# A change to a kernel

A Trainium2 kernel in Tile. Each change is traced through the code before it is run; then its result is given, and at the end why.

## The inputs

From the reference program:

~~~python
D_MODEL = 1024
BATCH = 1
SEQ = 1024
DEPTH = 1
CHUNK = 64
Q_BLOCK = 128
GMLP_BLOCK = 128
A_GROUPS = 4
A_GDIM = 64
A_WIDTH = A_GROUPS * A_GDIM
B_HEADS = 4
B_QK_DIM = 64
B_V_DIM = 2 * B_QK_DIM
B_WIDTH = B_HEADS * B_V_DIM
C_HEADS = 4
C_HEAD_DIM = 64
C_WIDTH = C_HEADS * C_HEAD_DIM
IDX_HEADS = 8
IDX_DIM = 32
TOPK_MAX = 256
MIX_WIDTH = A_WIDTH + B_WIDTH + C_WIDTH
FFN_HIDDEN = -(-8 * D_MODEL // (3 * 256)) * 256
OFF_A_U = 0
OFF_A_V = OFF_A_U + A_WIDTH
OFF_B_Q = OFF_A_V + A_WIDTH
OFF_B_K = OFF_B_Q + B_HEADS * 2 * B_QK_DIM
OFF_B_V = OFF_B_K + B_HEADS * 2 * B_QK_DIM
OFF_C_Q = OFF_B_V + B_WIDTH
OFF_C_K = OFF_C_Q + C_WIDTH
OFF_C_V = OFF_C_K + C_WIDTH
OFF_I_Q = OFF_C_V + C_WIDTH
OFF_I_K = OFF_I_Q + IDX_HEADS * IDX_DIM
OFF_I_W = OFF_I_K + IDX_DIM
IN_WIDTH = OFF_I_W + IDX_HEADS
DEEPNORM_ALPHA = (2 * DEPTH) ** 0.25
DEEPNORM_BETA = (8 * DEPTH) ** -0.25
LN_EPS = 1e-5
MIX_WIDTH_2 = D_MODEL
SB_WIDTH = D_MODEL // 2
SB_HEADS = 8
N_MOD = 6
EPS = 1e-6
def setup_inputs(seed=0):
    out = dict(first_inputs(seed))
    for name, value in second_inputs(seed + 1).items():
        if name != "x":
            out[name + "_2"] = value
    return out
def setup_inputs(seed=0):
    import zlib
    import numpy as np
    out = dict(_drawn_inputs(seed))
    spreads = {}
    factors = {'gmlp_b_s': 3.491,
     'gmlp_ln_g': 7.781,
     'gmlp_ln_b': 33.21,
     'lam_q1': 161.04,
     'lam_k2': 161.362,
     'diff_subln_g': 3.305,
     'ln2_b': 2.735,
     'b_cond_2': 3.582,
     'lam_k1': 3.887}
    for name, (base, spread) in spreads.items():
        noise = np.random.default_rng([zlib.crc32(name.encode()), seed]).standard_normal(out[name].shape)
        drawn = base * np.exp(spread * noise) if base else spread * noise
        out[name] = jnp.asarray(drawn.astype(out[name].dtype))
    for name, factor in factors.items():
        out[name] = (out[name] * factor).astype(out[name].dtype)
    return out
~~~

## The kernel

This version passes the check below. Parts that the changes do not touch are left out, as marked.

~~~python
import math
from itertools import chain
from contextlib import ExitStack
import concourse.bass as bass
import concourse.tile as tile
from concourse import mybir
from concourse._compat import with_exitstack
F32 = mybir.dt.float32
F32R = mybir.dt.float32r
BF16 = mybir.dt.bfloat16
F16 = mybir.dt.float16
I32 = mybir.dt.int32
U32 = mybir.dt.uint32
AF = mybir.ActivationFunctionType
OP = mybir.AluOpType
AX = mybir.AxisListType
PSUM = bass.MemoryType.PSUM
DRAM = bass.MemoryType.DRAM
S = 1024
D = 1024
P = 128
NB = S // P
KT = D // P
# ... lines 24 to 27 left out
LAM_INIT = 0.8 - 0.6 * math.exp(-0.3 * 0)
LN_EPS = 1e-5
RMS_EPS = 1e-6
BIG = 1.0e30
FMAX = 3.0e38
@with_exitstack
def two_blocks(ctx: ExitStack, tc: tile.TileContext, a, dbg=None):
    nc = tc.nc
    V, A, T, G, DMA = nc.vector, nc.scalar, nc.tensor, nc.gpsimd, nc.sync
    dbg = dbg or {}
    cst = ctx.enter_context(tc.tile_pool(name="cst", bufs=1))
    strm = ctx.enter_context(tc.tile_pool(name="strm", bufs=1))
    sml = ctx.enter_context(tc.tile_pool(name="sml", bufs=4))
    ps = ctx.enter_context(tc.tile_pool(name="ps", bufs=2, space=PSUM))
    dr = ctx.enter_context(tc.tile_pool(name="dr", bufs=1, space=DRAM))
    def pool(name, side="left"):
# ... lines 44 to 49 stand in the diff
        t = cst.tile(shape, dtype, name=name)
        DMA.dma_start(t, a[name] if src is None else src)
        return t
    def ps_mm(n, name="pmm"):
        t = ps.tile([P, 512], F32, tag="mm", name=name)
        return t[:, :n]
    def ps_tr():
        return ps.tile([P, 4, P], F32, tag="tr", name="ptr")
    def ps_lg():
        return ps.tile([P, 2, 512], F32, tag="lg", name="plg")
    def soon():
        return tc.high_priority(offset=4000)
    def split(hi, lo, src, hi_eng="act", lo_eng="dve"):
        if hi_eng == "act":
            A.copy(hi, src)
        else:
            V.tensor_copy(hi, src)
        eng = V if lo_eng == "dve" else G
        eng.tensor_tensor(lo, src, hi.bitcast(F32), op=OP.subtract)
    def load_split(src, shape, hi_eng="act", lo_eng="dve", alloc=slot):
        r = slot("raw", shape, F32, "raw")
        DMA.dma_start(r, src)
        h = alloc("w", shape, F32R, "wh")
        l = alloc("w", shape, F32R, "wl")
        with soon():
            split(h, l, r, hi_eng, lo_eng)
        return h, l
    def mm3(out, lh, ll, rh, rl, start, stop):
        T.matmul(out, lh, rh, start=start, stop=False)
        T.matmul(out, lh, rl, start=False, stop=False)
        T.matmul(out, ll, rh, start=False, stop=stop)
    def rsqrt(v, n):
        y = sml.tile([P, n], F32, tag=f"rs{n}", name="rs_y")
        t = sml.tile([P, n], F32, tag=f"rt{n}", name="rs_t")
        V.tensor_single_scalar(t.bitcast(I32), v.bitcast(I32), 1, op=OP.logical_shift_right)
        V.tensor_scalar(y.bitcast(I32), t.bitcast(I32), -1.0, 1597463007.0, op0=OP.mult, op1=OP.add)
        V.tensor_single_scalar(v, v, -0.5, op=OP.mult)
        for _ in range(3):
            if n == 1:
                V.scalar_tensor_tensor(t, y, v, y, op0=OP.mult, op1=OP.mult)
            else:
                V.tensor_tensor(t, y, y, op=OP.mult)
                V.tensor_tensor(t, t, v, op=OP.mult)
            V.scalar_tensor_tensor(y, t, 1.5, y, op0=OP.add, op1=OP.mult)
        return y
    def row(t, src):
        DMA.dma_start(t, src.partition_broadcast(P))
        return t
    p1, p1_done = pool("p1")
    xpool, x_done = pool("xpool", "right")
    xh, xl = [], []
    def load_x(k):
        r = slot("raw", [P, S], F32, "raw_x")
        DMA.dma_start(r, a["xT"][:, k, :])
        h = xpool.tile([P, S], F32R, name=f"xh{k}")
        l = xpool.tile([P, S], F32R, name=f"xl{k}")
        split(h, l, r)
        xh.append(h)
        xl.append(l)
    U0N = 296
    wu0 = []
    for i, (k0, nk) in enumerate(((0, 3), (3, 3), (6, 2))):
        h, l = load_split(a["wu0"][:, k0:k0 + nk, :], [P, nk, U0N], hi_eng="dve", lo_eng="pool")
        wu0.append((h, l, k0, nk))
        for k in range(k0, k0 + nk):
            load_x(k)
    ident = const("ident", [P, P])
    dist = p1.tile([P, S], F32, name="dist")
    DMA.dma_start(dist, a["dist"])
    qscale = p1.tile([P, 6], F32, name="qscale")
    DMA.dma_start(qscale, a["qscale"])
    def x_at(lo, k, t, n):
        return (xl if lo else xh)[k][:, t:t + n]
    def gemm_tm(wt, tb, n, at=x_at):
        o = ps_mm(n)
        for h, l, k0, nk in wt:
            for j in range(nk):
                k = k0 + j
                T.matmul(o, at(0, k, tb * P, P), h[:, j, :], start=(k == 0), stop=False)
                T.matmul(o, at(0, k, tb * P, P), l[:, j, :], start=False, stop=False)
                T.matmul(o, at(1, k, tb * P, P), h[:, j, :], start=False, stop=(k == KT - 1))
        return o
    def load_tm(src, lo_eng="pool"):
        out = []
        for k0 in (0, 4):
            h, l = load_split(src[:, k0:k0 + 4, :], [P, 4, 256], lo_eng=lo_eng)
            out.append((h, l, k0, 4))
        return out
    def gemm_fm(wt, th, at=x_at):
        h, l = wt
        o = ps_mm(512)
        for k in range(KT):
            mm3(o, h[:, k, :], l[:, k, :], at(0, k, th * 512, 512), at(1, k, th * 512, 512), k == 0, k == KT - 1)
        return o
    qk_d = [[dr.tile([P, S], F32, name=f"qkd{u}_{i}") for i in range(4)] for u in range(6)]
    bv_d = dr.tile([P, NB, 512], F32, name="bv_d")
    cv_d = dr.tile([P, NB, 256], F32, name="cv_d")
    mix_d = dr.tile([P, NB, D], F32, name="mix_d")
    GT = dict(tag="g", bufs=6)
    kp = p1.tile([P, S], F32R, name="kp", **GT)
    iw = p1.tile([P, NB, 8], F32, name="iw")
    def u0_out(tb, o):
        cv = xpool.tile([P, 256], F32, tag="cv", bufs=1, name="cv")
        A.copy(cv, o[:, 0:256])
        DMA.dma_start(cv_d[:, tb, :], cv)
        V.tensor_single_scalar(iw[:, tb, :], o[:, 256:264], 1.0 / 16.0, op=OP.mult)
        ka = xpool.tile([P, 4, 32], F32R, tag="ka", bufs=1, name="ka")
        kin = o[:, 264:296]
        kb = kin[:, None, :].to_broadcast([P, 2, 32])
        A.copy(ka[:, 0::2, :], kb)
        V.tensor_tensor(ka[:, 1::2, :], kb, ka[:, 0::2, :].bitcast(F32), op=OP.subtract)
        pt = ps_tr()
        T.transpose(pt[:, 0, :], ka.rearrange("p a b -> p (a b)").bitcast(F32), ident)
        A.copy(kp[:, tb * P:(tb + 1) * P], pt[:, 0, :])
    lgs = [ps_lg(), ps_lg()]
    first = [ps_mm(U0N), ps_mm(U0N)] + [lgs[i // 2][:, i % 2, :U0N] for i in range(4)]
    for h, l, k0, nk in wu0:
        for j in range(nk):
            k = k0 + j
            for tb, o in enumerate(first):
                tsl = slice(tb * P, (tb + 1) * P)
                T.matmul(o, xh[k][:, tsl], h[:, j, :], start=(k == 0), stop=False)
                T.matmul(o, xh[k][:, tsl], l[:, j, :], start=False, stop=False)
                T.matmul(o, xl[k][:, tsl], h[:, j, :], start=False, stop=(k == KT - 1))
    for tb, o in enumerate(first):
        u0_out(tb, o)
    for tb in range(len(first), NB):
        u0_out(tb, gemm_tm(wu0, tb, U0N))
    wiq = load_tm(a["wiq"], lo_eng="dve")
    xi_t = p1.tile([P, 4224], F32, name="xi")
    xi = {}
    off = 0
    for blk in range(2, NB):
        L = (blk + 1) * P
        xi[blk] = xi_t[:, off:off + L]
        off += L
    def key_chunks(L):
# ... lines 187 to 217 stand in the diff
    class TopkSet:
        def __init__(self, blks, on_act):
            self.blks, self.on_act, self.n = blks, on_act, len(blks)
            t = lambda nm, dt: p1.tile([P, self.n], dt, name=f"{nm}_{blks[0]}")
            self.cand, self.nxt, self.miss = t("cand", I32), t("nxt", I32), t("miss", I32)
            self.cnt, self.neg, self.lim = t("cnt", F32), t("neg", F32), t("lim", F32)
            self.junk = tie if on_act else junk_d
            if on_act:
                self.lo, self.hi, self.keep = t("lo", I32), t("hi", I32), t("keep", F32)
        def count_dve(self, i, thr, op):
            L = (self.blks[i] + 1) * P
            V.tensor_scalar(self.junk[:, :L], xi[self.blks[i]], thr, None, op0=op, op1=OP.add,
                            accum_out=self.cnt[:, i:i + 1])
        def init(self):
            for i in range(self.n):
                self.count_dve(i, 0.0, OP.is_ge)
                L = (self.blks[i] + 1) * P
                G.memset(self.lim[:, i:i + 1], float(2 * TOPK - L if self.on_act else TOPK))
            V.tensor_single_scalar(self.neg, self.cnt, float(TOPK), op=OP.is_lt)
            V.memset(self.cand, -(1 << 30) if self.on_act else 1 << 30)
            V.memset(self.nxt, (1 << 30) - 1 if self.on_act else -1 - (1 << 30))
            V.copy_predicated(self.cand, self.neg.bitcast(U32), self.nxt)
        def bit(self, bit):
            if bit:
                V.tensor_single_scalar(self.nxt, self.cand, 1 << (bit - 1), op=OP.bitwise_xor)
            else:
                V.tensor_copy(self.nxt, self.cand)
            for i in range(self.n):
                c = self.cand.bitcast(F32)[:, i:i + 1]
                if self.on_act:
                    L = (self.blks[i] + 1) * P
                    A.activation(junk_a[:, :L], xi[self.blks[i]], AF.Sign, bias=c, accum_out=self.cnt[:, i:i + 1])
                else:
                    self.count_dve(i, c, OP.is_ge)
            V.tensor_tensor(self.miss, self.cnt, self.lim, op=OP.is_lt)
            V.scalar_tensor_tensor(self.cand, self.miss, bit, self.nxt, op0=OP.logical_shift_left, op1=OP.bitwise_xor)
        def settle(self):
            if not self.on_act:
                return
            st, nxt, lo, hi, neg = self.cand, self.nxt, self.lo, self.hi, self.neg
            V.tensor_single_scalar(st, st, -2 ** 31, op=OP.bitwise_xor)
            V.tensor_scalar(neg, neg, -2.0, 1.0, op0=OP.mult, op1=OP.add)
            V.tensor_single_scalar(lo, st, 0xFFFF, op=OP.bitwise_and)
            V.tensor_single_scalar(hi, st, -65536, op=OP.bitwise_and)
            V.tensor_tensor(nxt, lo, neg, op=OP.add)
            V.tensor_single_scalar(lo, nxt, 0xFFFF, op=OP.bitwise_and)
            V.tensor_tensor(nxt, nxt, lo, op=OP.subtract)
            V.tensor_tensor(hi, hi, nxt, op=OP.add)
            V.tensor_tensor(hi, hi, lo, op=OP.bitwise_or)
            for i in range(self.n):
                self.count_dve(i, hi.bitcast(F32)[:, i:i + 1], OP.is_ge)
            V.tensor_single_scalar(self.keep, self.cnt, float(TOPK), op=OP.is_ge)
            V.copy_predicated(st, self.keep.bitcast(U32), hi)
        def mask(self):
            thr, cnt = self.cand.bitcast(F32), self.cnt
            for i, blk in enumerate(self.blks):
                L = (blk + 1) * P
                x = xi[blk]
                gt, eq = junk_d[:, :L], tie[:, :L]
                V.tensor_scalar(gt, x, thr[:, i:i + 1], None, op0=OP.is_gt, op1=OP.add, accum_out=cnt[:, i:i + 1])
                V.tensor_scalar(cnt[:, i:i + 1], cnt[:, i:i + 1], -1.0, float(TOPK), op0=OP.mult, op1=OP.add)
                V.tensor_single_scalar(x, x, thr[:, i:i + 1], op=OP.is_equal)
                V.tensor_tensor_scan(eq, x, x, 0.0, op0=OP.add, op1=OP.bypass)
# ... lines 281 to 335 stand in the diff
            t = pl.tile([P, S], F32R, tag="qk", bufs=bufs, name=f"qk{n}")
            DMA.dma_start(t.bitcast(F32)[0:64, :], src[i0][s * 64:(s + 1) * 64, :])
            DMA.dma_start(t.bitcast(F32)[64:128, :], src[i1][s * 64:(s + 1) * 64, :])
            out.append(t)
        return out
    def logits(qk, i, mask=None):
        q2h, q2l, k2 = qk
        L = (i + 1) * P
        nch, n = key_chunks(L)
        pl = ps_lg()
        isl = slice(i * P, L)
        for j, q in enumerate((q2h, q2l)):
            for c in range(nch):
                last = j == 1 and not (mask and c == nch - 1)
                T.matmul(pl[:, c, :n], q[:, isl], k2[:, c * n:(c + 1) * n], start=(j == 0), stop=last)
        if mask:
            e = L - (nch - 1) * n
            T.matmul(pl[:, nch - 1, e - P:e], mask[0], mask[1], start=False, stop=True)
        return pl[:, :nch, :L // nch], nch
    def expo(qk, i, bias, slope):
        L = (i + 1) * P
        pl, nch = logits(qk, i)
        e = p1.tile([P, S], F32, name="e", **GT)
        mn = sml.tile([P, 1], F32, tag="mn", name="mn", bufs=8)
        l = sml.tile([P, 1], F32, tag="l", name="l", bufs=8)
        V.tensor_tensor_reduce(chunked(e[:, :L], nch), pl, chunked(bias[:, :L], nch), -slope, FMAX, OP.add, OP.min, mn)
        A.activation(e[:, :L], e[:, :L], AF.Exp, scale=-1.0, bias=mn, accum_out=l)
        return e, l
    evn = [0]
    def probs_v(e, i, vt, nd, act_of, po=None):
        pt = e.rearrange("p (b t) -> p b t", t=P)
        for q in range(0, i + 1, 4):
            n = min(4, i + 1 - q)
            tr = ps_tr()
            for j in range(n):
                T.transpose(tr[:, j, :], pt[:, q + j, :], ident)
            evn[0] += 1
            if evn[0] % act_of[1] < act_of[0]:
                A.copy(pt[:, q:q + n, :], tr[:, :n, :])
            else:
                V.tensor_copy(pt[:, q:q + n, :], tr[:, :n, :])
        po = ps_tr()[:, 0, :nd] if po is None else po(nd)
# ... lines 378 to 428 stand in the diff
        DMA.dma_start(wsT, a["wsT"])
        G.memset(wsT[64:128, :, 0:64], 0.0)
        bs = const("bs", [P, 4])
        lng, lnb = gc[:, 512:768], gc[:, 768:1024]
        row(lng, a["gmlp_ln_g"])
        row(lnb, a["gmlp_ln_b"])
        vn_d = dr.tile([P, NB, 256], F32, name="vn_d")
        for q in range(4):
            vg = xpool.tile([P, 2, 256], F32, tag="stg", bufs=4, name="vg")
            for t in range(2):
                o = gemm_tm(wv, q * 2 + t, 256)
                with soon():
                    A.activation(vg[:, t, :], o, AF.Gelu_apprx_tanh)
            v3 = vg.rearrange("p t (g c) -> p (t g) c", c=64)
            mu = sml.tile([P, 8], F32, tag="mu", name="mu")
            V.reduce_sum(mu, v3, axis=AX.X)
            V.tensor_single_scalar(mu, mu, 1.0 / 64.0, op=OP.mult)
            V.tensor_tensor(v3, v3, mu[:, :, None].to_broadcast([P, 8, 64]), op=OP.subtract)
            sq = xpool.tile([P, 8, 64], F32, tag="stg", bufs=4, name="sqv")
            A.activation(sq, v3, AF.Square)
            va = sml.tile([P, 8], F32, tag="va", name="va")
            V.reduce_sum(va, sq, axis=AX.X)
            V.tensor_scalar(va, va, 1.0 / 64.0, LN_EPS, op0=OP.mult, op1=OP.add)
            rs = rsqrt(va, 8)
            V.tensor_tensor(v3, v3, rs[:, :, None].to_broadcast([P, 8, 64]), op=OP.mult)
# ... lines 454 to 459 stand in the diff
            DMA.dma_start(vg, vn_d[:, q * 2:q * 2 + 2, :])
            ug = xpool.tile([P, 2, 256], F32, tag="stg", bufs=4, name="ug")
            for t in range(2):
                o = gemm_tm(wu, q * 2 + t, 256)
                with soon():
                    A.activation(ug[:, t, :], o, AF.Gelu_apprx_tanh)
            for g in range(4):
                o = ps_mm(P)
                T.matmul(o, wsT[:, g, :], vg[:, :, g * 64:(g + 1) * 64], start=True, stop=True)
                ugg = ug[:, :, g * 64:(g + 1) * 64]
# ... lines 470 to 494 stand in the diff
    def acc_tile(name):
        return accp.tile([P, D], F32, tag="acc", bufs=8, name=name)
    class Act:
        def __init__(self, pl, name):
            self.pl, self.name, self.t = pl, name, {}
        def half(self, th):
            if th not in self.t:
                self.t[th] = [self.pl.tile([P, KT, 512], F32R, tag="act", bufs=4, name=f"{self.name}{th}{p}")
                              for p in "hl"]
            return self.t[th]
        def __call__(self, lo, k, t, n):
            return self.t[t // 512][lo][:, k, t % 512:t % 512 + n]
        def put(self, x, tb):
            hi, lo = self.half(tb // 4)
            ts = slice(tb % 4 * P, (tb % 4 + 1) * P)
            for q in (0, 4):
                tr = ps_tr()
                for j in range(4):
                    T.transpose(tr[:, j, :], x[:, (q + j) * P:(q + j + 1) * P], ident)
                A.copy(hi[:, q:q + 4, ts], tr)
                V.tensor_tensor(lo[:, q:q + 4, ts], tr, hi[:, q:q + 4, ts].bitcast(F32), op=OP.subtract)
    def wout_all(pl, src):
        out = []
        for k in range(KT):
            r = slot("raw", [P, D], F32, "raw")
            DMA.dma_start(r, src[k])
            h = pl.tile([P, D], F32R, name=f"woh{k}")
            l = pl.tile([P, D], F32R, name=f"wol{k}")
            split(h, l, r, lo_eng="pool" if k % 2 else "dve")
            out.append((h, l))
        return out
    def norm_stats(x):
        st = sml.tile([P, 2, 6], F32, tag="bst", name="bst")
        for c in range(2):
            V.bn_stats(st[:, c, :], x[:, c * 512:(c + 1) * 512])
        mv = sml.tile([P, 2], F32, tag="mv", name="mv")
        V.bn_aggr(mv, st)
        va = sml.tile([P, 1], F32, tag="va1", name="va1")
        V.tensor_scalar_add(va, mv[:, 1:2], LN_EPS)
        return mv[:, 0:1], rsqrt(va, 1)
    def layer_norm(x, g, b, eng2):
        mu, rs = norm_stats(x)
        sh = sml.tile([P, 1], F32, tag="shift", name="shift")
        V.scalar_tensor_tensor(sh, mu, -1.0, rs, op0=OP.mult, op1=OP.mult)
        A.activation(x, x, AF.Identity, bias=sh, scale=rs)
        G.tensor_tensor(x, x, g, op=OP.mult)
        eng2.tensor_tensor(x, x, b, op=OP.add)
    junk = cst.tile([P, D], BF16, name="junk")
    def rms_scale(x):
        ss = sml.tile([P, 1], F32, tag="ss", name="ss")
        A.activation(junk, x, AF.Square, accum_out=ss)
        V.tensor_scalar(ss, ss, 1.0 / D, RMS_EPS, op0=OP.mult, op1=OP.add)
        return rsqrt(ss, 1)
    def out_proj(wo, mix_t, into, norm, put, ahead):
        mt = {0: mix_t(0)}
        for tb in range(NB + ahead):
            if tb + 1 < NB:
# ... lines 552 to 554 left out
            if tb >= NB:
                continue
            mh, ml = mt.pop(tb)
            for dh in range(2):
                dsl = slice(dh * 512, (dh + 1) * 512)
                o = ps_mm(512)
                for k in range(KT):
                    wh, wl = wo[k]
                    T.matmul(o, mh[:, k, :], wh[:, dsl], start=(k == 0), stop=False)
                    T.matmul(o, mh[:, k, :], wl[:, dsl], start=False, stop=False)
                    T.matmul(o, ml[:, k, :], wh[:, dsl], start=False, stop=(k == KT - 1))
                into(tb, dsl, o)
            norm(tb)
    def transposed(tb, nk, mh, ml):
        m = slot("raw", [P, nk * P], F32, "mixrow")
        DMA.dma_start(m, mix_d[:, tb, 0:nk * P])
        for q in range(0, nk, 4):
            tr = ps_tr()
            for j in range(4):
                T.transpose(tr[:, j, :], m[:, (q + j) * P:(q + j + 1) * P], ident)
            A.copy(mh[:, q:q + 4, :], tr)
            V.tensor_tensor(ml[:, q:q + 4, :], tr, mh[:, q:q + 4, :].bitcast(F32), op=OP.subtract)
    wop, wo_done = pool("wop")
    wo = wout_all(wop, a["w_out"])
    g1 = row(slot("w", [P, D], F32, "ln1g"), a["ln1_g"])
    b1 = row(slot("w", [P, D], F32, "ln1b"), a["ln1_b"])
    x1 = Act(actp, "x1")
    acc = [acc_tile(f"acc{i}") for i in range(NB)]
    for tb in range(NB):
        DMA.dma_start(acc[tb], a["x"][tb * P:(tb + 1) * P, :])
    def mix1(tb):
        mh = slot("w", [P, KT, P], F32R, "mixh")
        ml = slot("w", [P, KT, P], F32R, "mixl")
        transposed(tb, 8, mh, ml)
        return mh, ml
    def res1(tb, dsl, o):
        V.scalar_tensor_tensor(acc[tb][:, dsl], acc[tb][:, dsl], ALPHA, o, op0=OP.mult, op1=OP.add)
    out_proj(wo, mix1, res1, lambda tb: layer_norm(acc[tb], g1, b1, V), lambda tb: x1.put(acc[tb], tb), 2)
    wo_done.close()
    x2_d = dr.tile([S, D], F32, name="x2_d")
    x3_d = dr.tile([S, D], F32, name="x3_d")
    mod_d = dr.tile([6, D], F32, name="mod_d")
    def ffn(pl, act, wg, wu, wd, first, into, after, extra=None, nlast=3, between=None):
        def gate_up(ft, th, g, u, hh, hl, c):
            pg = ps_lg()
            for n, (wh, wl) in enumerate((g, u)):
                for k in range(KT):
                    mm3(pg[:, n, :], wh[:, k, :], wl[:, k, :], act(0, k, th * 512, 512), act(1, k, th * 512, 512),
                        k == 0, k == KT - 1)
            s = pl.tile([P, 512], F32, tag="s", bufs=2, name="silu")
            with soon():
                A.activation(s, pg[:, 0, :], AF.Silu)
# ... lines 607 to 617 left out
        def down(hs, ws, tbs, off, put, done=None):
# ... lines 619 to 633 left out
        hs, ws = [], []
        nmain = NFT - nlast
        for ft in range(nmain):
# ... lines 637 to 645 left out
            if len(hs) == 2 or ft == nmain - 1:
                down(hs, ws, range(NB), 0, first if ft < 2 else into)
                hs, ws = [], []
        if between is not None:
            ws, last = [], None
            for th in range(2):
                hs = []
# ... lines 653 to 665 left out
        else:
            hs, ws = [], []
# ... lines 668 to 715 left out
        for tb in range(th * 4, th * 4 + 4):
            x2.put(acc[tb], tb)
    def after1(tb):
        if tb == 0:
            for nm, src in (("g2", a["ln2_g"]), ("b2", a["ln2_b"]), ("gm", mod_d[1]), ("sm", mod_d[0])):
                tail[nm] = row(fpool.tile([P, D], F32, tag="rows", bufs=4, name=nm), src)
# ... lines 722 to 740 left out
    G.affine_select(out=sbm[1], in_=sbm[1], pattern=[[-1, P]], compare_op=OP.is_gt, fill=-BIG, base=0,
                    channel_multiplier=1)
    QK2, LAG, PACE = 9, 4, 0.8
    def qk2_w(u, isk, early=False):
        return load_split(a["wqk2"][2 * u + isk], [P, KT, P], alloc=early_slot if early else slot)
    def early_slot(tag, shape, dtype, name):
        return p2.tile(shape, dtype, tag="qk", bufs=QK2, name=name) if tag == "w" else slot(tag, shape, dtype, name)
    def qk2_th(u, isk, wt, th):
        sf = 1.0 if isk else 0.125
        c = slice(th * 512, (th + 1) * 512)
        sh = p2.tile([P, 512], F32R, tag="stg", bufs=4, name="stgh2")
        sl = p2.tile([P, 512], F32R, tag="stg", bufs=4, name="stgl2")
# ... lines 753 to 758 left out
    def qk2_pieces(u):
        for isk in range(2):
            wt = qk2_w(u, isk)
# ... lines 762 to 764 left out
    def v2_w(half, early=False):
# ... lines 766 to 772 left out
        for tb in tbs:
            o = gemm_tm(wt, tb, 256, x2)
            t = p2.tile([P, 256], F32, tag="stg", bufs=4, name="v2")
# ... lines 776 to 778 left out
    def v2_pieces(half):
        wt = v2_w(half)
        for tb in range(0, NB, 2):
# ... lines 782 to 785 left out
    def pool_pieces(g):
        win = 2 << g
        PW = dict(tag="pw", bufs=3)
        wt = load_split(a["wu2"][g], [P, KT, P])
        u = p2.tile([P, S], F32, name="pu", **PW)
        for th in range(2):
# ... lines 792 to 796 left out
        sh = 1
# ... lines 798 to 810 left out
        for th in range(2):
            c = slice(th * 512, (th + 1) * 512)
            ph = p2.tile([P, 512], F32R, tag="stg", bufs=4, name="ph")
            pl = p2.tile([P, 512], F32R, tag="stg", bufs=4, name="pl")
# ... lines 815 to 817 left out
            mh = p2.tile([P, 512], F32R, tag="stg", bufs=4, name="mh")
            ml = p2.tile([P, 512], F32R, tag="stg", bufs=4, name="ml")
# ... lines 820 to 832 left out
    class Lane:
        def __init__(self, s):
            self.s, self.n, self.m, self.sb = s, 0, 0, {}
            self.qk = {0: load_qk(p2, QK2, qk2_d[0], s)}
        def weights(self):
            if self.n == 4 * NB:
                return
            u, i = divmod(self.n, NB)
            L = (i + 1) * P
            pl, nch = logits(self.qk[u], i, sbm)
            sa = acc_tile("sa")
            sb = acc_tile("sb")
            A.activation(chunked(sa[:, :L], nch), pl, AF.Sigmoid, scale=-1.0)
            A.activation(chunked(sb[:, :L], nch), pl, AF.Sigmoid)
            V.tensor_tensor_scan(sa[:, :L][:, ::-1], sa[:, :L][:, ::-1], sa[:, :L][:, ::-1], 1.0,
                                 op0=OP.mult, op1=OP.bypass)
            V.tensor_tensor(sb[:, :L - 1], sb[:, :L - 1], sa[:, 1:L], op=OP.mult)
            self.sb[self.n] = sb
            if i == NB - 1 and u < 3:
                self.qk[u + 1] = load_qk(p2, QK2, qk2_d[u + 1], self.s)
            self.n += 1
        def mix(self):
            u, i = divmod(self.m, NB)
            hs = slice(self.s * 64, (self.s + 1) * 64)
            vt = unit_tile(("v", u), lambda: load_v2(u))
            po = probs_v(self.sb.pop(self.m), i, vt[:, :, hs], 64, (1, 2), ps_mm)
            ot = unit_tile(("o", u, i // 4), lambda: p2.tile([P, 4, P], F32, tag="o", bufs=2, name="o2"))
            V.tensor_copy(ot[:, i % 4, hs], po)
            if self.s == 1:
                DMA.dma_start(mix_d[:, i, u * P:(u + 1) * P], ot[:, i % 4, :])
            self.m += 1
    early = [(u, isk, qk2_w(u, isk, u == 1)) for u in range(2) for isk in range(2)]
    wv0 = v2_w(0, True)
    for th in range(2):
        if th == 1:
            put_half(1)
        for u, isk, wt in early:
            qk2_th(u, isk, wt, th)
        v2_tbs(0, wv0, range(th * 4, th * 4 + 4))
    work = chain(qk2_pieces(2), v2_pieces(1), qk2_pieces(3), *(pool_pieces(g) for g in range(4)))
    lanes = [Lane(0), Lane(1)]
    credit, wo2 = 0.0, None
    lanes[0].weights()
    for n in range(4 * NB + LAG):
        live = [ln for s, ln in enumerate(lanes) if s * LAG <= n < 4 * NB + s * LAG]
# ... lines 878 to 905 left out
        if tb not in mx:
            mx[tb] = acc_tile("mix")
# ... lines 908 to 913 left out
        V.scalar_tensor_tensor(x, x, r, gpm, op0=OP.mult, op1=OP.mult)
        V.tensor_tensor(x, x, x2r[tb], op=OP.add)
        DMA.dma_start(x3_d[tb * P:(tb + 1) * P, :], x)
        r = rms_scale(x)
        V.scalar_tensor_tensor(x, x, r, gf, op0=OP.mult, op1=OP.mult)
        G.tensor_tensor(x, x, sf, op=OP.add)
# ... lines 920 to 924 left out
        if tb not in acc2:
# ... lines 926 to 944 left out
def layout(inp):
# ... lines 946 to 959 left out
    qk = []
# ... lines 961 to 1020 left out
~~~

## The check

Each version is built for the chip and then run in the instruction-level simulator with its race detector on. The run must end, and the outputs must be finite and agree with the reference within bounds. A version can fail by a data race, a semaphore race, a deadlock, NaN or inf, wrong values, a read of memory that it has not written, or a refusal by the build. The simulator fills memory that was never written with NaN and refuses most reads of bytes that still belong to an earlier tile. Tile gives a tile its slot at its first write; tiles of one tag take their slots in the order in which the code first writes them, while other ready work may be reordered; a deadlock over slots is found when the kernel is built. The race detector takes semaphore waits and drains, with what follows from them, as order. Queue order serves between TensorE's matmuls and transposes, except in the row-tile case below; on another engine it does not order a compute instruction's write after an earlier compute instruction's read, whatever the distance. It also counts as data races, when nothing orders them, two engines on one PSUM bank and 32-partition quadrant, reads included; two matmuls from different row tiles of one tiling mode into one bank and quadrant; and two Pool instructions in which different Q7 cores both read or both write the same 16 partitions, the cores being counted from each operand's start partition. A wait on an engine's compute instruction covers its earlier compute instructions. Most reads of SBUF or PSUM bytes last written under another tensor's name are refused, padding included.

## Change 1, to the kernel above

~~~diff
--- before.py
+++ after.py
@@ -44,6 +44,7 @@
         st = ExitStack()
         return st.enter_context(tc.tile_pool(name=name, bufs=1, side=side, reuse_waits="tile")), st
     SLOTS = {"raw": 3, "w": 6}
+    TPACE, FPACE, QKC = 1.1, 0.8, 9
     def slot(tag, shape, dtype, name):
         return strm.tile(shape, dtype, tag=tag, bufs=SLOTS[tag], name=name)
     def const(name, shape, dtype=F32, src=None):
@@ -187,31 +188,6 @@
         return (1, max(L, 256)) if L <= 512 else (2, L // 2)
     def chunked(t, nch):
         return t.rearrange("p (c n) -> p c n", c=nch)
-    for blk in (7, 5, 4, 6, 3, 2):
-        L = (blk + 1) * P
-        nch, n = key_chunks(L)
-        o = gemm_tm(wiq, blk, 256)
-        qa = p1.tile([P, 8, 4, 32], F32R, name="qa", **GT)
-        qb = o.rearrange("p (h d) -> p h d", d=32)[:, :, None, :].to_broadcast([P, 8, 2, 32])
-        A.copy(qa[:, :, 0:2, :], qb)
-        V.tensor_tensor(qa[:, :, 2:4, :], qb, qa[:, :, 0:2, :].bitcast(F32), op=OP.subtract)
-        qp = p1.tile([P, 8, P], F32R, name="qp", **GT)
-        for q in range(2):
-            pt = ps_tr()
-            for j in range(4):
-                T.transpose(pt[:, j, :], qa[:, q * 4 + j].rearrange("p a b -> p (a b)").bitcast(F32), ident)
-            A.copy(qp[:, q * 4:q * 4 + 4, :], pt)
-        for h in range(8):
-            pl = ps_lg()
-            for c in range(nch):
-                T.matmul(pl[:, c, :n], qp[:, h, :], kp[:, c * n:(c + 1) * n], start=True, stop=True)
-            r = p1.tile([P, S], F32, name="r", **GT)
-            A.activation(chunked(r[:, :L], nch), pl[:, :nch, :n], AF.Relu)
-            if h == 0:
-                V.tensor_scalar_mul(xi[blk], r[:, :L], iw[:, blk, 0:1])
-            else:
-                V.scalar_tensor_tensor(xi[blk], r[:, :L], iw[:, blk, h:h + 1], xi[blk], op0=OP.mult, op1=OP.add)
-        G.memset(xi[blk][0:64, L - 64:L], -FMAX)
     junk_a = p1.tile([P, S], BF16, name="junk_a")
     junk_d = p1.tile([P, S], F16, name="junk_d")
     tie = p1.tile([P, S], F16, name="tie")
@@ -281,55 +257,6 @@
                 V.scalar_tensor_tensor(eq, eq, cnt[:, i:i + 1], x, op0=OP.is_le, op1=OP.mult)
                 V.scalar_tensor_tensor(gt, gt, -1.0, eq, op0=OP.add, op1=OP.add)
                 V.scalar_tensor_tensor(x, gt, BIG, dist[:, (NB - 1 - blk) * P:][:, :L], op0=OP.mult, op1=OP.add)
-    sets = [TopkSet((7, 2), True), TopkSet((5, 4), True), TopkSet((6, 3), False)]
-    for t in sets:
-        t.init()
-    for bit in range(30, -1, -1):
-        for t in sets:
-            t.bit(bit)
-    for t in sets:
-        t.settle()
-    for t in sets:
-        t.mask()
-    subg = p1.tile([P, P], F32, name="subg")
-    row(subg, a["diff_subln_g"])
-    V.tensor_single_scalar(subg, subg, 1.0 - LAM_INIT, op=OP.mult)
-    lv = xpool.tile([P, 2, 2, 64], F32, tag="cv", bufs=1, name="lv")
-    for j, nm in enumerate(("lam_q1", "lam_q2", "lam_k1", "lam_k2")):
-        row(lv[:, j // 2, j % 2, :], a[nm])
-    V.tensor_tensor(lv[:, 0], lv[:, 0], lv[:, 1], op=OP.mult)
-    ls = sml.tile([P, 2], F32, tag="ls", bufs=1, name="ls")
-    V.reduce_sum(ls, lv[:, 0], axis=AX.X)
-    A.activation(ls, ls, AF.Exp)
-    neglam = p1.tile([P, 1], F32, name="neglam")
-    V.tensor_tensor(neglam, ls[:, 1:2], ls[:, 0:1], op=OP.subtract)
-    V.tensor_scalar_add(neglam, neglam, -LAM_INIT)
-    def bv_unit(half):
-        wt = load_tm(a["wbv"][half])
-        for tb in range(NB):
-            o = gemm_tm(wt, tb, 256)
-            t = xpool.tile([P, 256], F32, tag="cv", bufs=1, name="bv")
-            with soon():
-                V.tensor_copy(t, o)
-            DMA.dma_start(bv_d[:, tb, half * 256:(half + 1) * 256], t)
-    def qk_unit(u):
-        for isk in range(2):
-            wt = load_split(a["wqk"][2 * u + isk], [P, KT, P], lo_eng="pool")
-            for th in range(2):
-                c = slice(th * 512, (th + 1) * 512)
-                sh = xpool.tile([P, 512], F32R, tag="stg", bufs=4, name="stgh")
-                sl = xpool.tile([P, 512], F32R, tag="stg", bufs=4, name="stgl")
-                o = gemm_fm(wt, th)
-                with soon():
-                    if isk:
-                        A.copy(sh, o)
-                        V.tensor_tensor(sl, o, sh.bitcast(F32), op=OP.subtract)
-                    else:
-                        A.activation(sh, o, AF.Copy, scale=qscale[:, u:u + 1])
-                        V.scalar_tensor_tensor(sl, o, qscale[:, u:u + 1], sh.bitcast(F32),
-                                               op0=OP.mult, op1=OP.subtract)
-                DMA.dma_start(qk_d[u][2 * isk][:, c], sh.bitcast(F32))
-                DMA.dma_start(qk_d[u][2 * isk + 1][:, c], sl.bitcast(F32))
     def load_qk(pl, bufs, src, s):
         out = []
         for n, (i0, i1) in enumerate(((0, 0), (1, 1), (2, 3))):
@@ -378,51 +305,36 @@
         for b in range(i + 1):
             T.matmul(po, pt[:, b, :], vt[:, b, :], start=(b == 0), stop=(b == i))
         return po
-    def attn_b(h):
-        slope = 4.0 ** -(h + 1)
-        qk0 = load_qk(p1, 6, qk_d[h], 0)
-        qk1 = load_qk(p1, 6, qk_d[h], 1)
-        vt = p1.tile([P, NB, P], F32, tag="v", bufs=1, name="vB")
-        DMA.dma_start(vt, bv_d[:, :, h * P:(h + 1) * P])
-        ot = p1.tile([P, NB, P], F32, tag="o", bufs=2, name="oB")
-        for i in range(NB):
-            L = (i + 1) * P
-            bias = dist[:, (NB - 1 - i) * P:]
-            e0, l0 = expo(qk0, i, bias, slope)
-            e1, l1 = expo(qk1, i, bias, slope)
-            r0 = sml.tile([P, 1], F32, tag="r0", name="r0", bufs=8)
-            cc = sml.tile([P, 1], F32, tag="cc", name="cc", bufs=8)
-            V.reciprocal(cc, l1)
-            V.reciprocal(r0, l0)
-            V.scalar_tensor_tensor(cc, cc, l0, neglam, op0=OP.mult, op1=OP.mult)
-            V.scalar_tensor_tensor(e0[:, :L], e1[:, :L], cc, e0[:, :L], op0=OP.mult, op1=OP.add)
-            po = probs_v(e0, i, vt, P, (1, 2))
-            V.tensor_scalar_mul(ot[:, i, :], po, r0)
-        sq = p1.tile([P, NB, P], F32, tag="o", bufs=2, name="sqB")
-        G.tensor_tensor(sq, ot, ot, op=OP.mult)
-        va = sml.tile([P, NB], F32, tag="vb", name="vb")
-        V.reduce_sum(va, sq, axis=AX.X)
-        V.tensor_scalar(va, va, 1.0 / P, LN_EPS, op0=OP.mult, op1=OP.add)
-        rs = rsqrt(va, NB)
-        V.tensor_tensor(ot, ot, rs[:, :, None].to_broadcast([P, NB, P]), op=OP.mult)
-        G.tensor_tensor(ot, ot, subg[:, None, :].to_broadcast([P, NB, P]), op=OP.mult)
-        DMA.dma_start(mix_d[:, :, 256 + h * P:256 + (h + 1) * P], ot)
-    def attn_c(j, qpool):
-        vt = p1.tile([P, NB, P], F32, tag="v", bufs=1, name="vC")
-        DMA.dma_start(vt, cv_d[:, :, j * P:(j + 1) * P])
-        ot = p1.tile([P, NB, P], F32, tag="o", bufs=2, name="oC")
-        qks = [load_qk(qpool, 6, qk_d[4 + j], s) for s in range(2)]
-        for i in range(NB):
-            for s in range(2):
-                slope = 4.0 ** -(2 * j + s + 1)
-                bias = xi[i] if i >= 2 else dist[:, (NB - 1 - i) * P:]
-                e, l = expo(qks[s], i, bias, slope)
-                r0 = sml.tile([P, 1], F32, tag="r0", name="r0", bufs=8)
-                V.reciprocal(r0, l)
-                po = probs_v(e, i, vt[:, :, s * 64:(s + 1) * 64], 64, (2, 3))
-                V.tensor_scalar_mul(ot[:, i, s * 64:(s + 1) * 64], po, r0)
-            DMA.dma_start(mix_d[:, i, 768 + j * P:768 + (j + 1) * P], ot[:, i, :])
-    def gmlp():
+    def bv_pieces(half):
+        wt = load_tm(a["wbv"][half])
+        for tb in range(NB):
+            o = gemm_tm(wt, tb, 256)
+            t = xpool.tile([P, 256], F32, tag="cv", bufs=1, name="bv")
+            with soon():
+                V.tensor_copy(t, o)
+            DMA.dma_start(bv_d[:, tb, half * 256:(half + 1) * 256], t)
+            if tb % 2:
+                yield
+    def qk_pieces(u):
+        for isk in range(2):
+            wt = load_split(a["wqk"][2 * u + isk], [P, KT, P], lo_eng="pool")
+            for th in range(2):
+                c = slice(th * 512, (th + 1) * 512)
+                sh = xpool.tile([P, 512], F32R, tag="stg", bufs=4, name="stgh")
+                sl = xpool.tile([P, 512], F32R, tag="stg", bufs=4, name="stgl")
+                o = gemm_fm(wt, th)
+                with soon():
+                    if isk:
+                        A.copy(sh, o)
+                        V.tensor_tensor(sl, o, sh.bitcast(F32), op=OP.subtract)
+                    else:
+                        A.activation(sh, o, AF.Copy, scale=qscale[:, u:u + 1])
+                        V.scalar_tensor_tensor(sl, o, qscale[:, u:u + 1], sh.bitcast(F32),
+                                               op0=OP.mult, op1=OP.subtract)
+                DMA.dma_start(qk_d[u][2 * isk][:, c], sh.bitcast(F32))
+                DMA.dma_start(qk_d[u][2 * isk + 1][:, c], sl.bitcast(F32))
+                yield
+    def gmlp_pieces():
         wv = load_tm(a["wav"])
         gc = p1.tile([P, 1024], F32, tag="o", bufs=2, name="gc")
         wsT = gc[:, 0:512].rearrange("p (g t) -> p g t", g=4)
@@ -454,6 +366,7 @@
             G.tensor_tensor(vg, vg, lng[:, None, :].to_broadcast([P, 2, 256]), op=OP.mult)
             G.tensor_tensor(vg, vg, lnb[:, None, :].to_broadcast([P, 2, 256]), op=OP.add)
             DMA.dma_start(vn_d[:, q * 2:q * 2 + 2, :], vg)
+            yield
         wu = load_tm(a["wau"])
         for q in range(4):
             vg = xpool.tile([P, 2, 256], F32, tag="stg", bufs=4, name="vg2")
@@ -470,25 +383,182 @@
                 V.scalar_tensor_tensor(ugg, o.rearrange("p (t c) -> p t c", c=64), bs[:, g:g + 1], ugg,
                                        op0=OP.add, op1=OP.mult)
             DMA.dma_start(mix_d[:, q * 2:q * 2 + 2, 0:256], ug)
-    gmlp()
-    for half in range(2):
-        bv_unit(half)
-    qk_unit(0)
-    qk_unit(1)
-    attn_b(0)
-    qk_unit(2)
-    attn_b(1)
-    qk_unit(3)
-    attn_b(2)
-    qk_unit(4)
-    qk_unit(5)
-    attn_b(3)
+            yield
+    SCORED = (7, 5, 4, 6, 3, 2)
+    iq = {}
+    for n, blk in enumerate(SCORED):
+        if n % 4 == 0:
+            iqt = p1.tile([P, 4, 256], F32, tag="qk", bufs=6, name="iq")
+        o = gemm_tm(wiq, blk, 256)
+        iq[blk] = iqt[:, n % 4, :]
+        (A.copy if n % 2 else V.tensor_copy)(iq[blk], o)
+    work = chain(gmlp_pieces(), bv_pieces(0), qk_pieces(0))
+    for blk in SCORED:
+        L = (blk + 1) * P
+        nch, n = key_chunks(L)
+        qa = p1.tile([P, 8, 4, 32], F32R, name="qa", **GT)
+        qb = iq[blk].rearrange("p (h d) -> p h d", d=32)[:, :, None, :].to_broadcast([P, 8, 2, 32])
+        A.copy(qa[:, :, 0:2, :], qb)
+        V.tensor_tensor(qa[:, :, 2:4, :], qb, qa[:, :, 0:2, :].bitcast(F32), op=OP.subtract)
+        qp = p1.tile([P, 8, P], F32R, name="qp", **GT)
+        for q in range(2):
+            pt = ps_tr()
+            for j in range(4):
+                T.transpose(pt[:, j, :], qa[:, q * 4 + j].rearrange("p a b -> p (a b)").bitcast(F32), ident)
+            A.copy(qp[:, q * 4:q * 4 + 4, :], pt)
+        for h in range(8):
+            pl = ps_lg()
+            for c in range(nch):
+                T.matmul(pl[:, c, :n], qp[:, h, :], kp[:, c * n:(c + 1) * n], start=True, stop=True)
+            r = p1.tile([P, S], F32, name="r", **GT)
+            A.activation(chunked(r[:, :L], nch), pl[:, :nch, :n], AF.Relu)
+            if h == 0:
+                V.tensor_scalar_mul(xi[blk], r[:, :L], iw[:, blk, 0:1])
+            else:
+                V.scalar_tensor_tensor(xi[blk], r[:, :L], iw[:, blk, h:h + 1], xi[blk], op0=OP.mult, op1=OP.add)
+            if h in (3, 7):
+                next(work, None)
+        G.memset(xi[blk][0:64, L - 64:L], -FMAX)
+    def topk():
+        sets = [TopkSet((7, 2), True), TopkSet((5, 4), True), TopkSet((6, 3), False)]
+        for t in sets:
+            t.init()
+        yield
+        for bit in range(30, -1, -1):
+            for t in sets:
+                t.bit(bit)
+            yield
+        for t in sets:
+            t.settle()
+        yield
+        for t in sets:
+            t.mask()
+            yield
+    class Paced:
+        def __init__(self, gen, pace):
+            self.gen, self.pace, self.credit = gen, pace, 0.0
+        def __call__(self):
+            self.credit += self.pace
+            while self.credit >= 1:
+                self.credit -= 1
+                if next(self.gen, True):
+                    return True
+    select = Paced(topk(), TPACE)
+    for _ in work:
+        select()
+    subg = p1.tile([P, P], F32, name="subg")
+    row(subg, a["diff_subln_g"])
+    V.tensor_single_scalar(subg, subg, 1.0 - LAM_INIT, op=OP.mult)
+    lv = xpool.tile([P, 2, 2, 64], F32, tag="cv", bufs=1, name="lv")
+    for j, nm in enumerate(("lam_q1", "lam_q2", "lam_k1", "lam_k2")):
+        row(lv[:, j // 2, j % 2, :], a[nm])
+    V.tensor_tensor(lv[:, 0], lv[:, 0], lv[:, 1], op=OP.mult)
+    ls = sml.tile([P, 2], F32, tag="ls", bufs=1, name="ls")
+    V.reduce_sum(ls, lv[:, 0], axis=AX.X)
+    A.activation(ls, ls, AF.Exp)
+    neglam = p1.tile([P, 1], F32, name="neglam")
+    V.tensor_tensor(neglam, ls[:, 1:2], ls[:, 0:1], op=OP.subtract)
+    V.tensor_scalar_add(neglam, neglam, -LAM_INIT)
+    class LaneB:
+        def __init__(self):
+            self.n = self.m = 0
+            self.e = {}
+        def weights(self):
+            if self.n == 4 * NB:
+                return
+            h, i = divmod(self.n, NB)
+            if i == 0:
+                self.qk = [load_qk(p1, 6, qk_d[h], m) for m in range(2)]
+            L = (i + 1) * P
+            bias = dist[:, (NB - 1 - i) * P:]
+            slope = 4.0 ** -(h + 1)
+            e0, l0 = expo(self.qk[0], i, bias, slope)
+            e1, l1 = expo(self.qk[1], i, bias, slope)
+            r0 = sml.tile([P, 1], F32, tag="r0", name="r0", bufs=8)
+            cc = sml.tile([P, 1], F32, tag="cc", name="cc", bufs=8)
+            V.reciprocal(cc, l1)
+            V.reciprocal(r0, l0)
+            V.scalar_tensor_tensor(cc, cc, l0, neglam, op0=OP.mult, op1=OP.mult)
+            V.scalar_tensor_tensor(e0[:, :L], e1[:, :L], cc, e0[:, :L], op0=OP.mult, op1=OP.add)
+            self.e[self.n] = e0, r0
+            self.n += 1
+        def mix(self):
+            h, i = divmod(self.m, NB)
+            if i == 0:
+                self.vt = p1.tile([P, NB, P], F32, tag="v", bufs=1, name="vB")
+                DMA.dma_start(self.vt, bv_d[:, :, h * P:(h + 1) * P])
+                self.ot = p1.tile([P, NB, P], F32, tag="o", bufs=2, name="oB")
+            e0, r0 = self.e.pop(self.m)
+            po = probs_v(e0, i, self.vt, P, (1, 2), ps_mm)
+            ot = self.ot
+            V.tensor_scalar_mul(ot[:, i, :], po, r0)
+            self.m += 1
+            if i < NB - 1:
+                return
+            sq = p1.tile([P, NB, P], F32, tag="o", bufs=2, name="sqB")
+            G.tensor_tensor(sq, ot, ot, op=OP.mult)
+            va = sml.tile([P, NB], F32, tag="vb", name="vb")
+            V.reduce_sum(va, sq, axis=AX.X)
+            V.tensor_scalar(va, va, 1.0 / P, LN_EPS, op0=OP.mult, op1=OP.add)
+            rs = rsqrt(va, NB)
+            V.tensor_tensor(ot, ot, rs[:, :, None].to_broadcast([P, NB, P]), op=OP.mult)
+            G.tensor_tensor(ot, ot, subg[:, None, :].to_broadcast([P, NB, P]), op=OP.mult)
+            DMA.dma_start(mix_d[:, :, 256 + h * P:256 + (h + 1) * P], ot)
+    class LaneC:
+        def __init__(self, qpool):
+            self.qpool = qpool
+            self.n = self.m = 0
+            self.e = {}
+            self.qk = {0: self.load(0)}
+        def load(self, j):
+            return [load_qk(self.qpool, QKC, qk_d[4 + j], s) for s in range(2)]
+        def weights(self):
+            if self.n == 2 * NB:
+                return
+            j, i = divmod(self.n, NB)
+            bias = xi[i] if i >= 2 else dist[:, (NB - 1 - i) * P:]
+            self.e[self.n] = []
+            for s in range(2):
+                e, l = expo(self.qk[j][s], i, bias, 4.0 ** -(2 * j + s + 1))
+                r0 = sml.tile([P, 1], F32, tag="r0", name="r0", bufs=8)
+                V.reciprocal(r0, l)
+                self.e[self.n].append((e, r0))
+            if i == NB - 1 and j == 0:
+                self.qk[1] = self.load(1)
+            self.n += 1
+        def mix(self):
+            j, i = divmod(self.m, NB)
+            if i == 0:
+                self.vt = p1.tile([P, NB, P], F32, tag="v", bufs=1, name="vC")
+                DMA.dma_start(self.vt, cv_d[:, :, j * P:(j + 1) * P])
+                self.ot = p1.tile([P, NB, P], F32, tag="o", bufs=2, name="oC")
+            ot = self.ot
+            for s, (e, r0) in enumerate(self.e.pop(self.m)):
+                hs = slice(s * 64, (s + 1) * 64)
+                po = probs_v(e, i, self.vt[:, :, hs], 64, (2, 3), ps_mm)
+                V.tensor_scalar_mul(ot[:, i, hs], po, r0)
+            DMA.dma_start(mix_d[:, i, 768 + j * P:768 + (j + 1) * P], ot[:, i, :])
+            self.m += 1
+    fill = Paced(chain(qk_pieces(1), bv_pieces(1), *(qk_pieces(u) for u in range(2, 6))), FPACE)
+    lane = LaneB()
+    lane.weights()
+    for n in range(4 * NB):
+        lane.weights()
+        fill()
+        select()
+        lane.mix()
+    for g in (fill.gen, select.gen):
+        for _ in g:
+            pass
     x_done.close()
     accp, _ = pool("accp", "right")
     ctx.push(_)
     qpool, q_done = pool("qpool", "right")
-    attn_c(0, qpool)
-    attn_c(1, qpool)
+    lane = LaneC(qpool)
+    lane.weights()
+    for n in range(2 * NB):
+        lane.weights()
+        lane.mix()
     q_done.close()
     p1_done.close()
     actp, act_done = pool("actp")
~~~

### Trace

1. The hunks, in order.
- Hunk 1 adds `TPACE, FPACE, QKC = 1.1, 0.8, 9`.
- Hunk 2 removes the indexer loop (tags "g", "mm", "tr", "lg", buffer `xi`).
- Hunk 3 removes the top-k driver, `subg`, `neglam`, `bv_unit`, `qk_unit`.
- Hunk 4 removes `attn_b` and `attn_c`, adds generators `bv_pieces`, `qk_pieces`, `gmlp_pieces`.
- Hunks 5 and 6 add `yield` to both gMLP loops.
- Hunk 6 also adds `iqt` (p1, tag "qk", bufs 6), the indexer interleaved with `work`, `topk`, `Paced`, `LaneB`, `LaneC`. `probs_v` now takes `ps_mm`; qpool "qk" goes from 6 to 9 bufs.

2. Python order. `key_chunks`, `gemm_tm`, `load_qk`, `expo` are defined before their new callers run. `n` from `enumerate(SCORED)` is rebound by `key_chunks` in the next loop. `Paced`: a bare `yield` gives None, exhaustion gives True. `po(nd)` with `ps_mm` gives `[P, 128]` or `[P, 64]`, one bank. Nothing raises here.

3. `iq`. n = 0..3 fill the first `iqt` (blocks 7, 5, 4, 6), n = 4, 5 the second (3, 2); each is 4096 B per partition, the size of a `load_qk` tile. `A.copy` and `V.tensor_copy` read PSUM fp32 and write SBUF fp32, both legal. Unwritten parts 2, 3 of the second tile are never read. Both tiles are released after block 2's `qa`, before any `load_qk` in p1. `wiq` holds 4 of 6 "w" slots; all six GEMMs precede `wav`, so these free without a cycle.

4. Piece count. gMLP yields 8, `bv_pieces` 4, `qk_pieces` 4. The indexer calls `next(work)` 6 × 2 = 12 times: 8 gMLP, 4 bv(0). `for _ in work` then runs qk(0)'s 4 pieces, `select` credit 4.4, 4 steps. So `init` comes after every `xi` write and the `G.memset(xi...)`. `topk` has 1 + 31 + 1 + 3 = 36 yields; 36 calls × 1.1 = 39.6 exhausts it before `LaneC` reads `xi[i]`.

5. "g" tag in the indexer: `kp`, `qa`, `qp` and rotating `r` in 6 slots; the pieces use "stg", "cv", "o", "w", "raw". `gc` takes one "o" slot and is finished before `oB`. "mm" tiles are each evacuated within their piece. No cycle forms.

6. Does a DRAM read precede its writer in trace order? At trip n, `weights()` handles item n+1, then `fill()`. After trip n, fill has run floor(0.8(n+1)) pieces: qk1 is 1–4, bv1 5–8, qk2 9–12, qk3 13–16, qk4 17–20, qk5 21–24.
- `qk_d[0]`: complete before the first `weights()`.
- `qk_d[1]`: read at n = 7, seven calls, 5.6 → 5 ≥ 4.
- `qk_d[2]`: n = 15, fifteen calls, 12.0 nominally, 12 needed. The margin is zero, so step 7 does the float sum.
- `qk_d[3]`: n = 23, 18.4 → 18 ≥ 16.
- `bv_d` for h = 2: `mix` at n = 16, 13 ≥ 8.
- `qk_d[4]`, `qk_d[5]`: the 24th piece runs at n = 29, before `LaneC` reads them.

7. Credit in doubles. 0.8 is stored as 0.8 + 0.4u, u = 2^-53 (mantissa 7205759403792794u; 1 = 9007199254740992u). Values in [1, 2) have spacing 2u; subtracting 1 is exact.
- Call 1: 7205759403792794.
- Call 2: 14411518807585588, even; minus 1 → 5404319552844596.
- Call 3: 12610078956637390 → 3602879701896398.
- Call 4: 10808639105689192 → 1801439850948200.
- Call 5: 9007199254740994 ≥ 1, piece 4 runs, remainder 2.
All sums stay even, so each five calls add 2u: call 10 leaves 4, call 15 leaves 6. Piece 12 runs at call 15 (n = 14). The two `DMA.dma_start(qk_d[u][2 * isk]...)` lines stand before `yield`, so `qk_d[2]` is fully written in trace order before n = 15. The `dr` tiles carry the dependency.

8. "qk" slots in LaneB: 6 tiles, 6 bufs. The load for h+1 follows `weights` of (h, 7), the last reader of the old six. The loads wait on the SP queue for the logits matmuls of item 8h+7. Those need "lg" slots, freed by earlier `tensor_tensor_reduce`, which need "g" slots freed by earlier `mix`, all traced before the load. No instruction traced after the load is needed.

9. "g" slots in LaneB. Live at trip n: `e0` of n, plus `e0`, `e1` of n+1; `e1` frees after the combine. Even in strict rotation, trip n+1's tiles (numbers 2n+2, 2n+3) reuse those of item n−2, mixed earlier. LaneC holds four of six: item n+1 reuses item n−2's pair, counting pairs in three positions. `r0` has 8 bufs with at most four live; `rs8`/`rt8` rotate between gMLP and LaneB at different times.

10. "v" (bufs 1) and "o" (bufs 2). `vB` of h+1 is loaded in `mix` at i = 0, after h's last `probs_v`. `oB` and `sqB` fill both slots; the next `oB` is first written after `sq` is reduced. `lv` in "cv" follows bv(0) and is released before bv(1)'s `t`.

11. LaneC "qk": `load(0)` takes 6 of 9; `load(1)` at item 7 comes after that item's `expo` calls, takes 3 free slots and 3 freed by j = 0 logits. One tag, one bufs value in qpool.

12. PSUM. `po` moves to "mm"; banks remain 2 + 2 + 4 = 8. `po` is a group with `start=(b == 0)`; the Trainium skill, PSUM — Partial Sum Buffer, states that a starting matmul clears bits only in its own bank, and `po` owns its bank tile. Fill's `gemm_fm` tile is evacuated by ACT then DVE, the second reading `sh`, so ordered. Its readers are traced before `po` of the same trip.

13. Engine neighbours. Top-k ACT writes to `junk_a` now interleave with Exp; all are tracked tile accesses outside any critical section. On Pool, `G.memset(xi[blk][0:64...])` sits among gMLP ops on different tiles, as do `lim` memsets; `G.tensor_tensor(sq, ot, ot)` waits on DVE writes. The core-overlap rule concerns the same 16 partitions, starting at 0 here, so cores align. `junk_d` and `tie` are used only by top-k.

14. Space. p1's "qk" tag keeps 24 KiB; all p1 tiles keep their sizes. qpool grows 24 → 36 KiB after `x_done.close()`: xpool held 64 KiB of x plus 8 KiB "stg" and 1.5 KiB; accp 32 KiB + qpool 36 KiB = 68 KiB is below that peak.

15. Weighing. No certain fault appears. The riskiest access is `load_qk(p1, 6, qk_d[2], m)` at n = 15, closed by the credit reaching 1 + 6u at call 15 with the DMAs before `yield`. A remaining possibility is a slot deadlock through reordering under `soon()`; no cycle was found in trace order. The arithmetic is unchanged. The version is forecast to pass.

Verdict before the run: it passes the check (chance of passing: 77 in 100).

### Result

The version passed the check.

## Why change 1 passed

A near version deadlocked:

~~~text
DeadlockException: Deadlock detected!
Tile wh_543 (needed by I-545, InstTensorCopy from kernel.py::65) is waiting for a slot of tag 'w' of pool 'strm' (bufs=6); all of that tag's slots are held by wh_456, wh_462, wh_537, wl_457, wl_463, wl_538.
Tile raw_1515 (needed by I-1516, InstDMACopy from kernel.py::72) is waiting for a slot of tag 'raw' (without tag= or offset=, a tile's tag is its name) of pool 'strm' (bufs=3); all of that tag's slots are held by raw_1055, raw_1061, raw_541.
Tile pmm_660 (needed by I-661, InstMatmult from kernel.py::129) is waiting for a slot of tag 'mm' of pool 'ps' (bufs=2); all of that tag's slots are held by pmm_556, pmm_582.
[cut]
~~~

From that version to this one:

~~~diff
--- before.py
+++ after.py
@@ -385,11 +385,18 @@
             DMA.dma_start(mix_d[:, q * 2:q * 2 + 2, 0:256], ug)
             yield
+    SCORED = (7, 5, 4, 6, 3, 2)
+    iq = {}
+    for n, blk in enumerate(SCORED):
+        if n % 4 == 0:
+            iqt = p1.tile([P, 4, 256], F32, tag="qk", bufs=6, name="iq")
+        o = gemm_tm(wiq, blk, 256)
+        iq[blk] = iqt[:, n % 4, :]
+        (A.copy if n % 2 else V.tensor_copy)(iq[blk], o)
     work = chain(gmlp_pieces(), bv_pieces(0), qk_pieces(0))
-    for blk in (7, 5, 4, 6, 3, 2):
+    for blk in SCORED:
         L = (blk + 1) * P
         nch, n = key_chunks(L)
-        o = gemm_tm(wiq, blk, 256)
         qa = p1.tile([P, 8, 4, 32], F32R, name="qa", **GT)
-        qb = o.rearrange("p (h d) -> p h d", d=32)[:, :, None, :].to_broadcast([P, 8, 2, 32])
+        qb = iq[blk].rearrange("p (h d) -> p h d", d=32)[:, :, None, :].to_broadcast([P, 8, 2, 32])
         A.copy(qa[:, :, 0:2, :], qb)
         V.tensor_tensor(qa[:, :, 2:4, :], qb, qa[:, :, 0:2, :].bitcast(F32), op=OP.subtract)
~~~

The tightest place is tag "w" of pool `strm`, `SLOTS = {"raw": 3, "w": 6}`. Each `load_tm` takes four "w" tiles (two halves, `wh` and `wl`), and `gemm_tm` needs all four. The rule comes from the code: a tile keeps its slot until its last reader, so two `load_tm` sets (8 tiles) cannot be live in 6 slots.

The near version kept `o = gemm_tm(wiq, blk, 256)` inside the indexer loop. `wiq` stayed live until block 2, while `next(work, None)` in block 7 already ran `load_tm(a["wav"])`. Counting tiles and instructions in trace order, the message's `wh_456`, `wl_457`, `wh_462`, `wl_463` are `wiq`, and `wh_537`, `wl_538` the first half of `wav`. `wh_543` gets no slot, and `raw_541`, its source, keeps a "raw" slot. The gMLP GEMMs of q = 0, `pmm_556` and `pmm_582`, hold both "mm" slots unfinished. `pmm_660`, the first gMLP GEMM of q = 1 (the piece at h = 7 of block 7), cannot start. Block 5's `wiq` GEMM comes after it in tag "mm", so `wiq` never frees. The build finds this cycle, so no program reaches a chip.

This version runs all six `gemm_tm(wiq, blk, 256)` in `for n, blk in enumerate(SCORED)` and copies them to `iq[blk]` before `work` starts. `wiq` is free when `wav` loads. The original kernel was safe because `gmlp()` followed the whole indexer. On the chip: not run.

The trace in hindsight. Step 3 decided it: "`wiq` holds 4 of 6 "w" slots; all six GEMMs precede `wav`". Step 15 ranked the `qk_d[2]` load as riskier; step 7's sums recount correctly.

Step 9 is false in "trip n+1's tiles (numbers 2n+2, 2n+3)": these belong to item n+1, written in trip n; trip n+1 writes 2n+4, 2n+5.

Step 13 is false in "starting at 0 here, so cores align": `G.memset(wsT[64:128, :, 0:64], 0.0)` starts at partition 64, so core 0 writes partitions 64–79. The run reports no race; what orders it is not printed. Step 13 is also false in "as do `lim` memsets": `init` is traced after all eight gMLP pieces, among the pieces of `qk_pieces(0)`.

The result settles step 15's doubt about a slot deadlock under `soon()` and step 14's space estimate.

To carry over. When generator pieces are interleaved into a loop, count for each shared tag the tiles held across the whole loop plus those a piece needs at once, against `bufs`: here 4 + 4 "w" tiles against 6.
